# A change to a kernel

A Trainium2 kernel in Tile for eight cores. Each change is traced through the code before it is run; then its result is given, and at the end why.

## The inputs

From the reference program:

~~~python
D_MODEL = 1024
BATCH = 1
SEQ = 1024
DEPTH = 2
H_DN = 4
DK_DN = 128
DV_DN = 128
DN_CONV = 4
DN_CHUNK = 64
H_FOX = 4
D_FOX = 128
D_DIFF = 64
H_DIFF = D_MODEL // (2 * D_DIFF)
ROPE_THETA = 10000.0
Q_BLOCK = 128
D_FF = 128 * ((8 * D_MODEL // 3 + 127) // 128)
FFN_CONV = 3
EPS = 1e-6
N_EVEN = (DEPTH + 1) // 2
N_ODD = DEPTH // 2
DN_QKV = H_DN * (2 * DK_DN + DV_DN)
EV_SIZES = (DN_QKV, H_DN * DV_DN, H_DN, H_DN, H_FOX * D_FOX, H_FOX * D_FOX, H_FOX * D_FOX, H_FOX)
EV_IN = DN_QKV + H_DN * DV_DN + 2 * H_DN + 3 * H_FOX * D_FOX + H_FOX
OD_IN = 3 * D_MODEL
kernel_name = 'hybrid_deltanet_fox_diffattn_convffn'
_drawn_inputs = setup_float32
def setup_float32(seed: int = 0) -> dict:
    key = jax.random.key(0)
    ks = jax.random.split(key, 20)
    f32 = jnp.float32
    nrm = lambda kk, shape, scale: jax.random.normal(kk, shape, f32) * scale
    dt = jnp.exp(jax.random.uniform(ks[5], (N_EVEN, H_DN), f32, math.log(1e-3), math.log(1e-1)))
    return {
        'x': nrm(ks[0], (BATCH, SEQ, D_MODEL), 1.0),
        'ev_norm_w': 1.0 + nrm(ks[1], (N_EVEN, D_MODEL), 0.02),
        'ev_w_in': nrm(ks[2], (N_EVEN, D_MODEL, EV_IN), D_MODEL ** -0.5),
        'dn_conv_w': nrm(ks[3], (N_EVEN, DN_CONV, DN_QKV), DN_CONV ** -0.5),
        'dn_a_log': jnp.log(jax.random.uniform(ks[4], (N_EVEN, H_DN), f32, 1.0, 16.0)),
        'dn_dt_bias': dt + jnp.log(-jnp.expm1(-dt)),
        'dn_norm_w': 1.0 + nrm(ks[6], (N_EVEN, DV_DN), 0.02),
        'fox_f_bias': 2.0 + nrm(ks[7], (N_EVEN, H_FOX), 0.5),
        'ev_w_out': nrm(ks[8], (N_EVEN, D_MODEL, D_MODEL), D_MODEL ** -0.5),
        'od_norm_w': 1.0 + nrm(ks[9], (N_ODD, D_MODEL), 0.02),
        'od_w_in': nrm(ks[10], (N_ODD, D_MODEL, OD_IN), D_MODEL ** -0.5),
        'diff_lambda': nrm(ks[11], (N_ODD, 4, D_DIFF), 0.1),
        'diff_subln_w': 1.0 + nrm(ks[12], (N_ODD, 2 * D_DIFF), 0.02),
        'od_w_out': nrm(ks[13], (N_ODD, D_MODEL, D_MODEL), D_MODEL ** -0.5),
        'ffn_norm_w': 1.0 + nrm(ks[14], (DEPTH, D_MODEL), 0.02),
        'ffn_w_up': nrm(ks[15], (DEPTH, D_MODEL, 2 * D_FF), D_MODEL ** -0.5),
        'ffn_conv_w': nrm(ks[16], (DEPTH, FFN_CONV, D_FF), FFN_CONV ** -0.5),
        'ffn_conv_b': nrm(ks[17], (DEPTH, D_FF), 0.02),
        'ffn_w_down': nrm(ks[18], (DEPTH, D_FF, D_MODEL), D_FF ** -0.5),
        'final_norm_w': 1.0 + nrm(ks[19], (D_MODEL,), 0.02),
    }
def setup_float32(seed=0):
    import zlib
    import numpy as np
    out = dict(_drawn_inputs(seed))
    spreads = {}
    factors = {'dn_norm_w': 5.028,
     'od_norm_w': 3.233,
     'diff_subln_w': 6.279,
     'ffn_norm_w': 2.696,
     'ffn_conv_b': 4.001,
     'final_norm_w': 2.837}
    for name, (base, spread) in spreads.items():
        noise = np.random.default_rng([zlib.crc32(name.encode()), seed]).standard_normal(out[name].shape)
        drawn = base * np.exp(spread * noise) if base else spread * noise
        out[name] = __import__('jax').numpy.asarray(drawn.astype(out[name].dtype))
    for name, factor in factors.items():
        out[name] = (out[name] * factor).astype(out[name].dtype)
    return out
def setup_inputs():
    return {k: jnp.asarray(v).astype(jnp.bfloat16) for k, v in setup_float32(0).items()}
~~~

## The kernel

This version passes the check below. Parts that the changes do not touch are left out, as marked.

~~~python
import math
import numpy as np
from concourse import bass, mybir
BF = mybir.dt.bfloat16
F16 = mybir.dt.float16
F32 = mybir.dt.float32
ALU = mybir.AluOpType
AF = mybir.ActivationFunctionType
AX = mybir.AxisListType.X
RG = [list(range(8))]
D = 1024
FF = 2816
FC = FF // 8
EPS = 1e-6
NEG = -1.0e9
LAMBDA_INIT = 0.8 - 0.6 * math.exp(-0.3)
DBG = None
def input_shard_spec():
    return {"x": (None, ("core_a", "core_b", "hbm"), None)}
def _bf16(a):
    import ml_dtypes
    return np.ascontiguousarray(a).astype(ml_dtypes.bfloat16)
def _constants():
# ... lines 24 to 43 left out
    cs = np.concatenate([np.tile(np.cos(ang), (4, 1)), np.tile(np.sin(ang), (4, 1))], axis=1)
# ... lines 45 to 50 left out
class _Gate:
    def __init__(self, tc):
        self.tc = tc
    def __call__(self, dma, behind, order_only=False):
        self.tc.add_manual_dep(
            dma.ins,
            behind.ins.name,
            mybir.DependencyInfo(
                mybir.DependencyClass.NoSync if order_only else mybir.DependencyClass.Sync, mybir.DependencyReason.DATA
            ),
            reason="load window",
        )
        return dma
def kernel(tc, ins, outs):
    nc = tc.nc
    out = outs[0]
    V, S, G, T, SY = nc.vector, nc.scalar, nc.gpsimd, nc.tensor, nc.sync
# ... lines 68 to 75 left out
    gate = _Gate(tc)
    from contextlib import ExitStack
    with ExitStack() as st:
        P = st.enter_context(tc.sbuf_pool(name="persist", bufs=1))
        W = st.enter_context(tc.sbuf_pool(name="work", bufs=2))
# ... lines 81 to 83 left out
        PSA = stA.enter_context(tc.psum_pool(name="psuma", bufs=1))
        def psa(name="a", dt=F32, shape=(128, 512)):
            return PSA.tile(list(shape), dt, name=name, tag="a", bufs=4)
        def dump(ap):
            n = ap.free_size()
            dt_ = P.tile([128, n], BF, name="dbgt")
            V.tensor_copy(out=dt_[:], in_=ap)
            SY.dma_start(out=out[0].rearrange("(p a) d -> p (a d)", p=128)[:, 0:n], in_=dt_[:])
        epsd = P.tile([128, 1], F32, name="epsd")
        V.memset(epsd[:], EPS)
        warm_t = P.tile([128, 1], F32, name="warm_t")
        def act_table(func, after):
            n = after.shape[0]
            S.activation(out=warm_t[0:n, :], in_=after, func=func, scale=0.0, bias=epsd[0:n, :])
        def bcast(cc, k, sendt, recvt, **kw):
            cc.remote_dma_broadcast_einops(recvt, sendt, remote_sem=cc.sems[k], **kw)
            cc.wait_inc(cc.sems[k], 16, acquire=[recvt])
        expo = P.tile([128, 2, 8], F32, name="expo")
        V.memset(expo[:, 0, :], -0.5)
        V.memset(expo[:, 1, :], 0.5)
        def power(dst, src, a):
            return G.tensor_tensor(out=dst, in0=src, in1=expo[:, a, 0 : src.free_size()], op=ALU.pow)
        def inv_sqrt(dst, src):
            V.tensor_scalar(out=dst, in0=src, scalar1=EPS, scalar2=None, op0=ALU.add)
            return power(dst, dst, 0)
        def rstd_of(parts, n):
            ss = W.tile([128, 4], F32, name="ss", tag="ss")
            junk = W.tile([128, 512], F16, name="junk", tag="junk", bufs=1)
            for a, ap in enumerate(parts):
                m = ap.free_size()
                S.activation(
                    out=junk[:, 0:m], in_=ap, func=AF.Square, scale=n**-0.5, accum_out=ss[:, a : a + 1]
                )
            if len(parts) == 2:
                V.tensor_tensor(out=ss[:, 0:1], in0=ss[:, 0:1], in1=ss[:, 1:2], op=ALU.add)
            inv_sqrt(ss[:, 3:4], ss[:, 0:1])
            return ss[:, 3:4]
        def norm_t(xap, widx, name, ps):
            r = rstd_of([xap[:, 0:512], xap[:, 512:1024]], D)
            hn = W.tile([128, D], F16, name="hnrow", tag="hnrow", bufs=1)
            hT = W.tile([128, 8, 128], F16, name="hT" + name, tag="hT", bufs=1)
            V.tensor_scalar(out=hn[:, 0:512], in0=xap[:, 0:512], scalar1=r, scalar2=None, op0=ALU.mult)
            S.activation(out=hn[:, 512:1024], in_=xap[:, 512:1024], func=AF.Copy, scale=r)
            for g in range(2):
                p = ps("tp", F16, (128, 4, 128))
                for k in range(4):
                    T.transpose(p[:, k, :], hn[:, 512 * g + 128 * k : 512 * g + 128 * k + 128], ident)
                scale_t(hT, p, widx, 4 * g, 4)
            return hT, hn
        def scale_t(hT, p, widx, k0, n):
            V.tensor_tensor(
                out=hT[:, k0 : k0 + n, :],
                in0=p[:, 0:n, :],
                in1=nw[:, widx, k0 : k0 + n].unsqueeze(2).to_broadcast([128, n, 128]),
                op=ALU.mult,
            )
        def out_proj(steps, wt, pc, widx=None, ps=None, pieces=None):
# ... lines 141 to 150 left out
            rr = W.tile([128, 8, 132], F16, name="rr", tag="rr", bufs=1)
            x16 = W.tile([128, D], F16, name="x16", tag="hnrow", bufs=1)
            hT = W.tile([128, 8, 128], F16, name="hT", tag="hT", bufs=1)
            ss = W.tile([128, 4], F32, name="ss", tag="ss")
            junk = W.tile([128, 512], F16, name="junk", tag="junk", bufs=1)
# ... lines 156 to 178 left out
            def send_rstd(ps, func, behind):
                rs = W.tile([128, 132], F16, name="rs", tag="rs", bufs=1)
# ... lines 181 to 192 left out
        def half_mm(c, grp, wt, pc, count, done):
            for l_, r_ in grp:
                T.matmul(pc[c], lhsT=l_, rhs=wt(r_, c), start=(done[c] == 0), stop=(done[c] == count[c] - 1))
                done[c] += 1
        def gather_hn(cc, hT, ts):
            for g in range(4):
                bcast(cc, g, hT[:, 2 * g : 2 * g + 2, :], ts[g], repeat="R p k f -> S p R k f")
        def hn_tiles(pieces):
            hn = [W.tile([128, 8, 2, 128], F16, name=f"hn{g}", tag=f"hn{g}", bufs=1)[:] for g in range(2)]
            if len(pieces) == 3:
                return hn + [W.tile([128, 8, 4, 128], F16, name="hn2", tag="hn2", bufs=1)[:]]
            tail = W.tile([128, 2, 8, 2, 128], F16, name="hn2", tag="hn2", bufs=1)
            return hn + [tail[:, 0], tail[:, 1]]
        def at_k(hn, k):
            for t in hn:
                if k < t.shape[2]:
                    return t[:, :, k, :]
                k -= t.shape[2]
        def proj(outs_, hn, wfn, ks=range(8)):
            last = None
            for k in ks:
                for c, ap in outs_:
                    last = T.matmul(
                        ap, lhsT=wfn(k), rhs=at_k(hn, k)[:, 4 * c : 4 * c + 4, :], start=(k == 0), stop=(k == 7)
                    )
            return last
        def warm(p, n, src):
            for _ in range(n):
                T.matmul(p, lhsT=ident, rhs=src, start=True, stop=True)
        xb = L0.tile([128, 3 + D], BF, name="xb", tag="pad", bufs=2)[:, 0:D]
        SY.dma_start(out=xb, in_=ins["x"][0])
        c16 = P.tile([128, 1280], F16, name="c16")
# ... lines 225 to 227 left out
        nw = P.tile([128, 4, 8], BF, name="nw")
        SY.dma_start(out=nw[:, 0, :], in_=ins["ev_norm_w"][0].rearrange("(k p) -> p k", p=128))
        evw = ins["ev_w_in"][0].rearrange("(k p) c -> p k c", p=128)
        w12 = L0.tile([128, 8, 12], BF, name="w12")
        SY.dma_start(out=w12[:, :, 0:8], in_=evw[:, :, 2048:2056])
        SY.dma_start(out=w12[:, :, 8:12], in_=evw[:, :, 3592:3596])
        brow = L0.tile([128, 12], BF, name="brow")
# ... lines 235 to 237 left out
        wqkv = L0.tile([128, 8, 3, 128], BF, name="wqkv")
        def load_qkv(a):
            return SY.dma_start(
                out=wqkv[:, :, a, :], in_=evw[:, :, bass.ds(head * 128 + half * 2056 + 512 * a, 128)]
            )
        cbf = P.tile([128, 512], BF, name="cbf")
        idbf, neg_incl, neg_qk, onesbf = (cbf[:, 128 * a : 128 * a + 128] for a in range(4))
        SY.dma_start(out=cbf[:], in_=cbf_d[:, :])
        c32 = P.tile([128, 384], F32, name="c32")
# ... lines 247 to 249 left out
        cwt = L0.tile([128, 3, 4], BF, name="cwt")
# ... lines 251 to 254 left out
        alog = L0.tile([128, 4], BF, name="alog")
        SY.dma_start(out=alog[:], in_=ins["dn_a_log"][0].partition_broadcast(128))
        x32 = P.tile([128, D], F32, name="x32")
        hT0, hrow = norm_t(xb, 0, "0", psa)
        hn = hn_tiles((2, 2, 2, 2))
        gall = L0.tile([128, 8, 12], F32, name="gall")
        with tc.collective(replica_groups=RG, shared_outs=[*hn, gall[:]], sems=5) as cc:
# ... lines 262 to 266 left out
            gt = L0.tile([128, 3, 12], F32, name="gt")
            V.tensor_tensor(out=gt[:, 0, :], in0=pg[:], in1=brow[:], op=ALU.add)
            V.tensor_scalar(out=gt[:, 0, 0:4], in0=gt[:, 0, 0:4], scalar1=-1.0, scalar2=None, op0=ALU.mult)
            V.tensor_scalar(out=gt[:, 0, 8:12], in0=gt[:, 0, 8:12], scalar1=-1.0, scalar2=None, op0=ALU.mult)
# ... lines 271 to 273 left out
        V.tensor_copy(out=x32[:], in_=xb)
        def ld(**kw):
            return gate(SY.dma_start(**kw), gs_i)
        gate(load_qkv(0), gs_i)
        ld(out=c16[:, 128:1280], in_=c16_d[:, 128:1280])
        gate(load_qkv(2), gs_i)
        wz = L0.tile([128, 8, 512], BF, name="wz")
        ld(out=wz[:], in_=evw[:, :, 1536:2048])
        dnw = L0.tile([128, 128], BF, name="dnw")
        ld(out=dnw[:], in_=ins["dn_norm_w"][0].partition_broadcast(128))
        for a, nm_ in ((1, "ffn_norm_w"), (2, "od_norm_w"), (3, "ffn_norm_w")):
            ld(out=nw[:, a, :], in_=ins[nm_][a // 3 if a != 2 else 0].rearrange("(k p) -> p k", p=128))
        def load_wout(src, behind):
            t = P.tile([128, 8, D], BF, name="wout", tag="wout")
            s = src.rearrange("(k p) n -> p k n", p=128)
            for g in range(2):
                gate(SY.dma_start(out=t[:, 4 * g : 4 * g + 4, :], in_=s[:, 4 * g : 4 * g + 4, :]), behind)
            return t
        def load_wup(i, behind):
            t = P.tile([128, 8, 2, FC], BF, name="wup", tag="wup")
            src = ins["ffn_w_up"][i].rearrange("(k p) c -> p k c", p=128)
            for g in range(2):
                gate(SY.dma_start(out=t[:, :, g, :], in_=src[:, :, bass.ds(pid * FC + g * FF, FC)]), behind)
            return t
        def load_ffn_small(i, behind):
            cw = W.tile([128, 3, 4], BF, name="fcw", tag="fcw")
            src = ins["ffn_conv_w"][i].rearrange("t c -> c t")
            cb = ins["ffn_conv_b"][i].unsqueeze(1)
            for t in range(3):
                n = 128 if t < 2 else 96
                gate(SY.dma_start(out=cw[0:n, t, 0:3], in_=src[bass.ds(pid * FC + t * 128, n), :]), behind)
                gate(SY.dma_start(out=cw[0:n, t, 3:4], in_=cb[bass.ds(pid * FC + t * 128, n), :]), behind)
            return cw
        def load_wdown(i, behind):
            t = P.tile([128, 8, 3, D], BF, name="wdown", tag="wdown")
            src = ins["ffn_w_down"][i].rearrange("(r q) n -> q r n", r=8)
            for a in range(3):
                n = 128 if a < 2 else 96
                for g in range(2):
                    gate(
                        SY.dma_start(
                            out=t[0:n, 4 * g : 4 * g + 4, a, :], in_=src[128 * a : 128 * a + n, 4 * g : 4 * g + 4]
                        ),
                        behind,
                    )
            return t
# ... lines 320 to 324 left out
        osend = L0.tile([128, 8, 128], F16, name="osend")
        orx = L0.tile([128, 8, 128], F16, name="orx")
        kcol = gt[:, 1, 0:1]
        def gate_col(A, a):
            t = A.tile([128, 8], F32, name=f"gate{a}")
            V.tensor_copy(out=t[:], in_=gall[:, :, bass.ds(head + 4 * a, 1)].squeeze(2))
            return t
        def proj_v(dst, hn, wfn, ps, rr=None):
            for g in range(2):
                p = ps("pv", F32, (128, 4, 128))
                for b in range(4):
                    for k in range(8):
                        T.matmul(
                            p[:, b, :], lhsT=at_k(hn, k)[:, 4 * g + b, :], rhs=wfn(k), start=(k == 0), stop=(k == 7)
                        )
                if rr is None:
                    S.activation(out=dst[:, 4 * g : 4 * g + 4, :], in_=p[:], func=AF.Copy)
                else:
                    for b in range(4):
                        S.activation(
                            out=dst[:, 4 * g + b, :], in_=p[:, b, :], func=AF.Copy, scale=rr[:, 4 * g + b : 4 * g + b + 1]
                        )
        zs = L0.tile([128, 4, 128], F16, name="zs")
        def z_gate(A, ps, behind=None):
            pz = ps("pz")
            for k in range(8):
                T.matmul(pz[:], lhsT=hT0[:, k, :], rhs=wz[:, k, :], start=(k == 0), stop=(k == 7))
            zt = A.tile([128, 512], F32, name="zt")
            S.activation(out=zt[:], in_=pz[:], func=AF.Tanh, scale=0.5)
            first = V.scalar_tensor_tensor(
                out=zs[:].rearrange("p a b -> p (a b)"), in0=zt[:], scalar=1.0, in1=pz[:], op0=ALU.add, op1=ALU.mult
            )
            if behind is not None:
                gate(first, behind, order_only=True)
            V.scalar_tensor_tensor(
                out=zs[:], in0=zs[:], scalar=0.5, in1=dnw[:].unsqueeze(1).to_broadcast([128, 4, 128]), op0=ALU.mult, op1=ALU.mult
            )
        def deltanet():
            with ExitStack() as sa:
                A = sa.enter_context(tc.sbuf_pool(name="dn", bufs=1))
                PS0 = sa.enter_context(tc.psum_pool(name="psumd", bufs=1))
                def psc(name="c", dt=F32, shape=(128, 512)):
                    return PS0.tile(list(shape), dt, name=name, tag="c", bufs=2)
                def pse(name="e", dt=F32, shape=(128, 512)):
                    return PS0.tile(list(shape), dt, name=name, tag="e", bufs=3)
                def psf(name="f", dt=F32, shape=(128, 512)):
                    return PS0.tile(list(shape), dt, name=name, tag="f", bufs=3)
                gbeta = gate_col(A, 0)
                gdt = gate_col(A, 1)
                pk_ = [psf(f"pdn{c}") for c in range(2)]
                proj([(0, pk_[0][:]), (1, pk_[1][:])], hn, lambda k: wqkv[:, k, 1, :])
                cwf = A.tile([128, 3, 4], F32, name="cwf")
                V.tensor_copy(out=cwf[:], in_=cwt[:])
                dg = A.tile([128, 3, 4, 128], BF, name="dg", tag="dg")
                def diag(a, behind=None):
                    for t in range(4):
                        d_ = V.tensor_scalar(
                            out=dg[:, a, t, :], in0=idbf, scalar1=cwf[:, a, t : t + 1], scalar2=0.5, op0=ALU.mult, op1=ALU.mult
                        )
                        if behind is not None:
                            gate(d_, behind, order_only=True)
                def silu_half(dst, p):
                    th = A.tile([128, 512], F32, name="th", tag="th", bufs=2)
                    S.activation(out=th[:], in_=p, func=AF.Tanh)
                    return V.scalar_tensor_tensor(out=dst, in0=th[:], scalar=1.0, in1=p, op0=ALU.add, op1=ALU.mult)
                conv_mm = {}
                def conv_silu(a, p, norm, hook=None):
                    pad = A.tile([128, 3 + D], F16, name=f"pad{a}", tag="pad", bufs=2)
                    V.memset(pad[:, 0:3], 0.0)
                    sil = A.tile([128, D], F16, name=f"sil{a}")
                    for c in range(2):
                        sl = slice(512 * c, 512 * c + 512)
                        S.activation(out=pad[:, 3 + 512 * c : 515 + 512 * c], in_=p[c][:], func=AF.Copy)
                        pc = psf("pconv")
                        for t in range(4):
                            conv_mm[a, c] = T.matmul(
# ... lines 401 to 406 left out
                        if hook:
                            hook(c)
                        silu_half(sil[:, sl], pc[:])
                        if norm is not None:
                            sq = A.tile([128, 512], BF, name="sq", tag="sq", bufs=2)
                            V.tensor_tensor(out=sq[:], in0=sil[:, sl], in1=sil[:, sl], op=ALU.mult)
                            pn = pse("pn", F32, (128, 4))
                            for b in range(4):
                                T.matmul(
# ... lines 416 to 421 left out
                            V.tensor_scalar(
                                out=norm[:, 0, 4 * c : 4 * c + 4], in0=pn[:], scalar1=EPS, scalar2=None, op0=ALU.add
                            )
                            if a == 1:
                                cs4 = slice(4 * c, 4 * c + 4)
                                V.reciprocal(out=ecol[:, 4, cs4], in_=norm[:, 0, cs4])
                                V.tensor_tensor(out=ecol[:, 4, cs4], in0=ecol[:, 4, cs4], in1=ecol[:, 3, cs4], op=ALU.mult)
                    return sil
                Zps = {}
                def fill_zp(l):
                    Zps[l] = A.tile([128, 8, 128], F16, name=f"Zp{l}", tag="Zp", bufs=4)
                    G.tensor_copy(out=Zps[l][:], in_=ident.unsqueeze(1).to_broadcast([128, 8, 128]))
                for l in range(1, 5):
                    fill_zp(l)
                act_table(AF.Tanh, kcol)
                diag(1)
                ea = A.tile([128, 4], F32, name="ea")
                S.activation(out=ea[:], in_=alog[:], func=AF.Exp)
                ecol = A.tile([128, 6, 8], F32, name="ecol")
                S.activation(out=ecol[:, 3, :], in_=gbeta[:], func=AF.Exp)
                nk = A.tile([128, 3, 8], F32, name="nk")
                nq = A.tile([128, 1, 8], F32, name="nq")
                col = A.tile([128, 4, 8], F32, name="col")
                hl = A.tile([128, 2, 8], F16, name="hl")
                hl_i = []
                E = [A.tile([128, 4, 128], F16, name=f"E{g}") for g in range(2)]
# ... lines 448 to 484 left out
                def front(c):
                    if c == 0:
                        gate_sums()
                    else:
                        for g in range(2):
                            decay(E[g], g, neg_incl)
                kT = conv_silu(1, pk_, nk, front)
                AT = A.tile([128, 8, 128], F16, name="AT")
                Kbg = A.tile([128, 8, 256], F16, name="Kbg")
                KDQ = A.tile([128, 8, 256], F16, name="KDQ")
                for g in range(2):
# ... lines 496 to 500 left out
                    if g == 1:
                        kk = A.tile([128, 4, 128], F16, name="kk")
# ... lines 503 to 512 left out
                X = A.tile([128, 8, 128], F16, name="X")
                XT = A.tile([128, 8, 128], F16, name="XT")
                zp_i = {}
                def level(l):
                    s = 1 << l
                    ATls = A.tile([128, 8, 128], F16, name="ATl", tag="ATl", bufs=4)
# ... lines 519 to 525 left out
                    for g in range(2):
# ... lines 527 to 534 left out
                        def ev(t, odd):
                            return t[:, bs, :].rearrange("p b (n two s) -> p (b n) two s", two=2, s=s)[:, :, odd, :]
                        def ev1(t, b, odd):
                            return t[:, 4 * g + b, :].rearrange("p (n two s) -> p n two s", two=2, s=s)[:, :, odd, :]
# ... lines 539 to 556 left out
                        for b in range(4):
                            T.matmul(
                                px[:, 1, 64 * b : 64 * b + 64],
                                lhsT=Zp[:, 4 * g + b, :],
                                rhs=ev1(XT, b, 1),
                                start=True,
                                stop=True,
                            )
                        if l < 6:
                            S.activation(out=ev(X, 0), in_=px[:, 0, :].rearrange("p (bn s) -> p bn s", s=s), func=AF.Copy)
                        S.activation(out=ev(XT, 1), in_=px[:, 1, :].rearrange("p (bn s) -> p bn s", s=s), func=AF.Copy)
                for l in range(7):
                    level(l)
                    if l in (1, 2):
                        fill_zp(l + 4)
                for a, src in ((0, col[:, 0, :]), (1, col[:, 2, :]), (2, col[:, 1, :])):
                    S.activation(out=ecol[:, a, :], in_=src, func=AF.Exp)
                QgT = A.tile([128, 8, 128], F16, name="QgT")
                def k_part(g):
                    bs = slice(4 * g, 4 * g + 4)
                    p = pse("tpk", F16, (128, 4, 128))
                    for b in range(4):
                        T.transpose(p[:, b, :], kT[:, 512 * g + 128 * b : 512 * g + 128 * b + 128], ident)
                    for dst, a in ((Kbg, 0), (KDQ, 1)):
                        V.tensor_tensor(
                            out=dst[:, bs, 0:128], in0=p[:], in1=ecol[:, a, bs].unsqueeze(2).to_broadcast([128, 4, 128]), op=ALU.mult
                        )
                def v_part(g):
                    bs = slice(4 * g, 4 * g + 4)
                    p = pse("tpv", F16, (128, 4, 128))
                    for b in range(4):
                        T.transpose(p[:, b, :], vT[:, 512 * g + 128 * b : 512 * g + 128 * b + 128], ident)
                    V.tensor_tensor(
                        out=Kbg[:, bs, 128:256], in0=p[:], in1=nk[:, 2, bs].unsqueeze(2).to_broadcast([128, 4, 128]), op=ALU.mult
                    )
                def qk_part(g):
                    bs = slice(4 * g, 4 * g + 4)
                    V.tensor_tensor(
                        out=QgT[:, bs, :],
                        in0=qT[:, 512 * g : 512 * g + 512].rearrange("p (b c) -> p b c", b=4),
                        in1=eqs[g][:],
                        op=ALU.mult,
                    )
                    pq = pse("pqk", F32, (128, 4, 128))
                    for b in range(4):
                        sl = slice(512 * g + 128 * b, 512 * g + 128 * b + 128)
                        T.matmul(pq[:, b, :], lhsT=kT[:, sl], rhs=qT[:, sl], start=True, stop=True)
                    V.tensor_tensor(out=KDQ[:, bs, 128:256], in0=pq[:], in1=Er[g][:], op=ALU.mult)
                for a in (1, 2):
                    power(nk[:, a, :], nk[:, 0, :], a - 1)
                for dst, a in ((1, 1), (5, 3)):
                    e_ = V.tensor_tensor(out=ecol[:, dst, :], in0=ecol[:, a, :], in1=nk[:, 1, :], op=ALU.mult)
                    gate(e_, zp_i[1], order_only=True)
                for g in range(2):
                    k_part(g)
                eqs = [A.tile([128, 4, 128], F16, name=f"eq{g}") for g in range(2)]
                Er = [A.tile([128, 4, 128], F16, name=f"Er{g}") for g in range(2)]
                for g in range(2):
                    decay(eqs[g][:], g)
                    G.tensor_tensor(
                        out=Er[g][:], in0=E[g][:], in1=nk[:, 1, 4 * g : 4 * g + 4].unsqueeze(2).to_broadcast([128, 4, 128]), op=ALU.mult
                    )
                diag(0, hl_i[0])
                diag(2, hl_i[0])
                for a in (0, 2):
                    p = [psf(f"pdn{c}") for c in range(2)]
                    for c in range(2):
                        proj([(c, p[c][:])], hn, lambda k: wqkv[:, k, a, :])
                    if a == 0:
                        qT = conv_silu(0, p, nq)
                        for g in range(2):
                            qk_part(g)
                    else:
                        vT = conv_silu(2, p, None)
                        for g in range(2):
                            v_part(g)
                WU = A.tile([128, 8, 256], F16, name="WU")
                MT = A.tile([128, 8, 128], F16, name="MT")
                PT = A.tile([128, 8, 128], F16, name="PT")
                for g in range(4):
                    p = psc("pwu", F32, (128, 2, 256))
                    for b in range(2):
                        T.matmul(p[:, b, 0:256], lhsT=XT[:, 2 * g + b, :], rhs=Kbg[:, 2 * g + b, :], start=True, stop=True)
                    bs = slice(2 * g, 2 * g + 2)
                    if g % 2:
                        V.tensor_tensor(
                            out=WU[:, bs, :], in0=p[:], in1=ecol[:, 5, bs].unsqueeze(2).to_broadcast([128, 2, 256]), op=ALU.mult
                        )
                    else:
                        for b in range(2):
                            S.activation(
                                out=WU[:, 2 * g + b, :], in_=p[:, b, :], func=AF.Copy, scale=ecol[:, 5, 2 * g + b : 2 * g + b + 1]
                            )
                    p2 = pse("pmp", F32, (128, 2, 256))
                    for b in range(2):
                        T.matmul(p2[:, b, :], lhsT=WU[:, 2 * g + b, 0:128], rhs=KDQ[:, 2 * g + b, :], start=True, stop=True)
                    S.activation(out=MT[:, bs, :], in_=p2[:, :, 0:128], func=AF.Copy, scale=-1.0)
                    V.tensor_tensor(out=PT[:, bs, :], in0=QgT[:, bs, :], in1=p2[:, :, 128:256], op=ALU.subtract)
                S16 = A.tile([128, 8, 128], F16, name="S16")
                S32 = A.tile([128, 2, 128], F32, name="S32")
                sq = A.tile([128, 128], F16, name="osq", tag="osq", bufs=2)
                so = A.tile([128, 3, 8], F32, name="so")
                po = [pse("po", F32, (128, 4, 128)) for _ in range(2)]
                for b in range(8):
                    o_ = po[b // 4][:, b % 4, :]
                    if b < 7:
                        p = psc("pst", F32, (128, 128))
                        T.matmul(p[:], lhsT=KDQ[:, b, 0:128], rhs=WU[:, b, 128:256], start=True, stop=(b == 0))
                        if b > 0:
                            T.matmul(p[:], lhsT=MT[:, b, :], rhs=S16[:, b, :], start=False, stop=True)
                            V.scalar_tensor_tensor(
                                out=S16[:, b + 1, :], in0=S32[:, b % 2, :], scalar=ecol[:, 2, b : b + 1], in1=p[:], op0=ALU.mult, op1=ALU.add
                            )
                            upd = V.scalar_tensor_tensor(
                                out=S32[:, (b + 1) % 2, :], in0=S32[:, b % 2, :], scalar=ecol[:, 2, b : b + 1], in1=p[:], op0=ALU.mult, op1=ALU.add
                            )
                        else:
                            V.tensor_copy(out=S16[:, 1, :], in_=p[:])
                            S.activation(out=S32[:, 1, :], in_=p[:], func=AF.Copy)
                    if b > 0:
                        T.matmul(o_, lhsT=PT[:, b, :], rhs=S16[:, b, :], start=True, stop=False)
                    T.matmul(o_, lhsT=KDQ[:, b, 128:256], rhs=WU[:, b, 128:256], start=(b == 0), stop=True)
                    S.activation(out=sq[:], in_=o_, func=AF.Square, scale=128.0**-0.5, accum_out=so[:, 0, b : b + 1])
                    if b in (4, 6, 7):
                        bs = {4: slice(0, 4), 6: slice(4, 6), 7: slice(6, 8)}[b]
                        gate(
                            V.scalar_tensor_tensor(
                                out=so[:, 1, bs], in0=nq[:, 0, bs], scalar=128.0 * EPS, in1=so[:, 0, bs], op0=ALU.mult, op1=ALU.add
                            ),
                            upd,
                            order_only=True,
                        )
                        power(so[:, 2, bs], so[:, 1, bs], 0)
                z_gate(A, psf, upd)
                for b0, n in ((0, 4), (4, 2), (6, 2)):
                    bs = slice(b0, b0 + n)
                    gate(
                        V.tensor_tensor(
                            out=osend[:, bs, :],
                            in0=po[b0 // 4][:, b0 % 4 : b0 % 4 + n, :],
                            in1=so[:, 2, bs].unsqueeze(2).to_broadcast([128, n, 128]),
                            op=ALU.mult,
                        ),
                        upd,
                        order_only=True,
                    )
        def fox():
            with ExitStack() as sa:
                A = sa.enter_context(tc.sbuf_pool(name="fox", bufs=1))
                PS0 = sa.enter_context(tc.psum_pool(name="psumx", bufs=1))
                def psf(name="f", dt=F32, shape=(128, 512)):
                    return PS0.tile(list(shape), dt, name=name, tag="f", bufs=4)
                def pst0(name="t", dt=F32, shape=(128, 512)):
                    return PS0.tile(list(shape), dt, name=name, tag="t", bufs=2)
                def pso(name="o", dt=F32, shape=(128, 128)):
                    return PS0.tile(list(shape), dt, name=name, tag="o", bufs=2)
                glf = gate_col(A, 2)
                act_table(AF.Exp, kcol)
                kfT = A.tile([128, D], F16, name="kfT")
                qfT = A.tile([128, D], F16, name="qfT")
                for a, dst, sc in ((1, kfT, 1.0), (0, qfT, 128.0 ** -0.5)):
                    pp = [psf("pqk") for _ in range(2)]
                    proj([(c, pp[c][:]) for c in range(2)], hn, lambda k: wqkv[:, k, a, :])
                    for c in range(2):
                        S.activation(out=dst[:, 512 * c : 512 * c + 512], in_=pp[c][:], func=AF.Copy, scale=sc)
                ex = A.tile([128, 8], F32, name="ex")
                V.memset(ex[:, 0:1], 0.0)
                for b in range(7):
                    V.tensor_tensor(out=ex[:, b + 1 : b + 2], in0=ex[:, b : b + 1], in1=glf[:, b : b + 1], op=ALU.add)
                pcs = psf("pcf", F32, (128, 8))
                T.matmul(pcs[:], lhsT=ucum, rhs=glf[:], start=True, stop=False)
                T.matmul(pcs[:], lhsT=ones32, rhs=ex[:], start=False, stop=True)
                ccol = A.tile([128, 8], F32, name="ccol")
                V.tensor_copy(out=ccol[:], in_=pcs[:])
                crow = A.tile([128, 8, 128], F32, name="crow")
                for g in range(2):
                    p = psf("prow", F32, (128, 4, 128))
                    for b in range(4):
                        T.matmul(
                            p[:, b, :],
                            lhsT=ccol[:, 4 * g + b : 4 * g + b + 1].to_broadcast([128, 128]),
                            rhs=id32,
                            start=True,
                            stop=True,
                        )
                    S.activation(out=crow[:, 4 * g : 4 * g + 4, :], in_=p[:], func=AF.Copy)
                vf = A.tile([128, 8, 128], F16, name="vf")
                proj_v(vf, hn, lambda k: wqkv[:, k, 2, :], psf)
                crowf = crow[:].rearrange("p a b -> p (a b)")
                mx = A.tile([128, 8, 2], F32, name="mx")
                nm = A.tile([128, 8], F32, name="nm")
                den = A.tile([128, 2, 8], F32, name="den")
                for i in range(7, -1, -1):
                    N = 128 * (i + 1)
                    qs = qfT[:, 128 * i : 128 * i + 128]
                    nch = (N + 511) // 512
                    scr = A.tile([128, D], F32, name="scr", tag="scr", bufs=2)
                    for ch in range(nch):
                        n0, n1 = 512 * ch, min(512 * ch + 512, N)
                        n = n1 - n0
                        p = psf("pmx")
                        T.matmul(p[:, 0:n], lhsT=qs, rhs=kfT[:, n0:n1], start=True, stop=(n1 != N))
                        if n1 == N:
                            T.matmul(p[:, n - 128 : n], lhsT=idbf, rhs=neg_qk, start=False, stop=True)
                        V.tensor_tensor_reduce(
                            out=scr[:, n0:n1],
                            in0=p[:, 0:n],
                            in1=crowf[:, n0:n1],
                            scale=1.0,
                            scalar=-3.0e38,
                            op0=ALU.subtract,
                            op1=ALU.max,
                            accum_out=mx[:, i, ch : ch + 1],
# ... lines 770 to 773 left out
                    PF = A.tile([128, D], F16, name="PF", tag="PF", bufs=2)
# ... lines 775 to 782 left out
                    PFT = A.tile([128, 8, 128], F16, name="PFT", tag="PFT", bufs=2)
                    S.activation(out=PFT[:, 0 : i + 1, :], in_=pt[:, 0 : i + 1, :], func=AF.Copy)
                    p = pso("pof")
                    for j in range(i + 1):
                        T.matmul(p[:], lhsT=vf[:, j, :], rhs=PFT[:, j, :], start=(j == 0), stop=(j == i))
                    S.activation(out=osend[:, i, :], in_=p[:], func=AF.Copy)
                    if i == 4:
                        z_gate(A, psf)
        with tc.If(half == 0) as cmp:
            deltanet()
        with cmp.Else():
            fox()
        with tc.collective(replica_groups=RG, shared_outs=[orx[:]], sems=1) as cc:
            bcast(cc, 0, osend[:], orx[:], rearrange="R p S f -> S p R f")
        if DBG == "osend":
            dump(osend[:].rearrange("p a b -> p (a b)")); return
        PS1 = st.enter_context(tc.psum_pool(name="psum1", bufs=1))
        def pss(name="s", dt=F32, shape=(128, 512)):
            return PS1.tile(list(shape), dt, name=name, tag="s", bufs=5)
        def pst(name="t", dt=F32, shape=(128, 512)):
            return PS1.tile(list(shape), dt, name=name, tag="t", bufs=3)
        oh = orx[:].rearrange("p (h e) f -> p h e f", e=2)
        warm(pss("warm")[:], 6, osend[:, 4:8, :])
        og = L0.tile([128, 4, 128], F16, name="og")
        V.tensor_tensor(out=og[:], in0=zs[:], in1=oh[:, :, 0, :], op=ALU.mult)
        ogT = L0.tile([128, 4, 128], F16, name="ogT")
        p = pst("pog", F16, (128, 4, 128))
        for h in range(4):
            T.transpose(p[:, h, :], og[:, h, :], ident)
        V.tensor_copy(out=ogT[:], in_=p[:])
        def wo0(r, c):
            return wout0[:, r, 512 * c : 512 * c + 512]
        gof = [(oh[:, h, 1, :], 4 + h) for h in range(4)]
        gdn = [(ogT[:, h, :], h) for h in range(4)]
        hnrr = out_proj(
            [(0, gof), (1, gof), (0, gdn), (1, gdn)], wo0, [pst("pout")[:], pst("pout")[:]], widx=1, ps=pss, pieces=(2, 2, 4)
        )
        if DBG == "x1":
            dump(x32[:]); return
        def ffn(i, wup, cw, wdown, hnrr, on_gather=None, widx=None):
            fst = ExitStack()
            FP = fst.enter_context(tc.sbuf_pool(name=f"ffn{i}", bufs=2))
            cf = FP.tile([128, 3, 4], F32, name="fcf", tag="fcf")
# ... lines 826 to 830 left out
            hr = [FP.tile([128, 8, 128], F16, name=f"hr{t}", tag=f"hr{t}", bufs=1) for t in range(3)]
            gact = []
            pgs = [[pss("pgate") for _ in range(2)] for _ in range(2)] + [[pss("pgate"), pst("pgate")]]
            def gate_mm(t, ks):
                return proj(
                    [(c, pgs[t][c][0 : tm[t], :]) for c in range(2)],
                    hn,
                    lambda k: wup[:, k, 0, 128 * t : 128 * t + tm[t]],
                    ks=ks,
                )
            for g in range(2):
                for t in range(3):
                    behind = gate_mm(t, range(2 * g, 2 * g + 2))
            if on_gather:
                on_gather(behind)
            send_rstd(pst, AF.Silu, behind)
            for t in range(3):
                gate_mm(t, range(4, 8))
            with tc.collective(replica_groups=RG, shared_outs=[h[:] for h in hr], sems=3) as cc:
                for t in range(3):
                    m = tm[t]
                    gp = FP.tile([128, 2 + D], F16, name="gp", tag="gp")
                    V.memset(gp[:, 0:2], 0.0)
                    a2 = FP.tile([128, D], F16, name="a2", tag="a2")
# ... lines 855 to 861 left out
                    S.activation(
                        out=a2[0:m, :], in_=gp[0:m, 2 : 2 + D], func=AF.Identity, scale=cf[0:m, t, 2:3], bias=cf[0:m, t, 3:4]
                    )
                    t1 = FP.tile([128, D], F16, name="t1", tag="t1")
                    t0 = FP.tile([128, D], F16, name="t0", tag="t0")
                    S.activation(out=t1[0:m, :], in_=gp[0:m, 1 : 1 + D], func=AF.Copy, scale=cf[0:m, t, 1:2])
                    V.tensor_scalar(out=t0[0:m, :], in0=gp[0:m, 0:D], scalar1=cf[0:m, t, 0:1], scalar2=None, op0=ALU.mult)
                    V.tensor_tensor(out=t1[0:m, :], in0=t1[0:m, :], in1=a2[0:m, :], op=ALU.add)
                    V.tensor_tensor(out=t1[0:m, :], in0=t1[0:m, :], in1=t0[0:m, :], op=ALU.add)
                    ga = FP.tile([128, D], F16, name=f"ga{t}", tag=f"ga{t}", bufs=1)
                    S.activation(out=ga[0:m, :], in_=t1[0:m, :], func=AF.Silu)
# ... lines 873 to 876 left out
                for t in range(3):
                    m = tm[t]
                    hm = FP.tile([128, 8, 128], F16, name="hm", tag="hm")
                    if t == 2:
                        V.memset(hm[96:128, :, :], 0.0)
                    for c in range(2):
                        p = pst("pval") if t == 0 else pss("pval")
                        proj(
                            [(c, p[0:m, :])],
# ... lines 886 to 907 left out
        MID = st.enter_context(tc.sbuf_pool(name="mid", bufs=1))
        wat = MID.tile([128, 8, 3, 128], BF, name="wat")
        odw = ins["od_w_in"][0].rearrange("(k p) c -> p k c", p=128)
        cs = MID.tile([128, 2048], F16, name="cs")
        lamv = MID.tile([128, 4, 64], BF, name="lamv")
        subw = MID.tile([128, 2], BF, name="subw")
        finw = MID.tile([128, D], BF, name="finw")
        wout1 = None
        def load_mid(behind):
            nonlocal wout1
            for a in (1, 0, 2):
                gate(SY.dma_start(out=wat[:, :, a, :], in_=odw[:, :, bass.ds(pid * 128 + D * a, 128)]), behind)
            gate(SY.dma_start(out=cs[:], in_=cs_d[:, :]), behind)
            gate(SY.dma_start(out=lamv[:], in_=ins["diff_lambda"][0].partition_broadcast(128)), behind)
            gate(SY.dma_start(out=subw[:, 0:1], in_=ins["diff_subln_w"][0].unsqueeze(1)), behind)
            gate(SY.dma_start(out=finw[:], in_=ins["final_norm_w"][:].partition_broadcast(128)), behind)
            wout1 = load_wout(ins["od_w_out"][0], behind)
# ... lines 925 to 930 left out
        fins = [L1.tile([128, D], F16, name=f"rope{a}") for a in range(2)]
# ... lines 932 to 940 left out
        csr = L1.tile([128, 2, 8, 128], F16, name="csr")
# ... lines 942 to 946 left out
        for a in (1, 0):
            fin = fins[a]
            raw = L1.tile([128, D], F16, name="raw", tag="raw", bufs=2)
            tt = L1.tile([128, D], F16, name="ropet", tag="ropet", bufs=2)
# ... lines 951 to 964 left out
        prd = L1.tile([128, 2, 64], F32, name="prd")
        lv = lamv[:].rearrange("p (a two) d -> p a two d", two=2)
        gate(V.tensor_tensor(out=prd[:], in0=lv[:, :, 0, :], in1=lv[:, :, 1, :], op=ALU.mult), roped)
        lam = L1.tile([128, 4], F32, name="lam")
        V.tensor_reduce(out=lam[:, 0:2], in_=prd[:], axis=AX, op=ALU.add)
        S.activation(out=lam[:, 0:2], in_=lam[:, 0:2], func=AF.Exp)
        V.tensor_tensor(out=lam[:, 2:3], in0=lam[:, 1:2], in1=lam[:, 0:1], op=ALU.subtract)
        V.tensor_scalar(out=lam[:, 2:3], in0=lam[:, 2:3], scalar1=-LAMBDA_INIT, scalar2=None, op0=ALU.add)
        subf = L1.tile([128, 1], F32, name="subf")
        gate(V.tensor_scalar(out=subf[:], in0=subw[:, 0:1], scalar1=1.0 - LAMBDA_INIT, scalar2=None, op0=ALU.mult), roped)
        kT2, qT2 = qk2
        v2 = L1.tile([128, 8, 128], F16, name="v2")
        rcol = L1.tile([128, 8], F32, name="rcol")
        V.tensor_copy(out=rcol[:], in_=rr[:, :, 128])
# ... lines 979 to 981 left out
        orc = L1.tile([128, 8, 128], F16, name="orc")
        oall = L1.tile([128, 8, 128], F32, name="oall")
        mx2 = L1.tile([128, 8, 2, 2], F32, name="mx2")
        rat = L1.tile([128, 8], F32, name="rat")
        nm2 = L1.tile([128, 8, 2], F32, name="nm2")
        dn2 = L1.tile([128, 8, 2, 2], F32, name="dn2")
        V.memset(dn2[:], 0.0)
        ds2 = L1.tile([128, 8, 2], F32, name="ds2")
        rd2 = L1.tile([128, 8, 2], F32, name="rd2")
        sso = L1.tile([128, 3, 8], F32, name="sso")
        for i in range(7, -1, -1):
            qs = slice(128 * i, 128 * i + 128)
            N = 128 * (i + 1)
            nch = (N + 511) // 512
            E = L1.tile([128, 2, D], F16, name="E", tag="E", bufs=2)
# ... lines 997 to 1046 left out
            PdT = L1.tile([128, 8, 128], F16, name="PdT", tag="PdT", bufs=2)
# ... lines 1048 to 1054 left out
            osq = L1.tile([128, 128], F16, name="osq", tag="osq", bufs=2)
            S.activation(out=osq[:], in_=po2[:], func=AF.Square, scale=rd2[:, i, 0:1], accum_out=sso[:, 0, i : i + 1])
            V.tensor_scalar(out=oall[:, i, :], in0=po2[:], scalar1=rd2[:, i, 0:1], scalar2=None, op0=ALU.mult)
        V.tensor_scalar(out=sso[:, 1, :], in0=sso[:, 0, :], scalar1=1.0 / 128, scalar2=None, op0=ALU.mult)
        inv_sqrt(sso[:, 2, :], sso[:, 1, :])
        on = L1.tile([128, 8, 128], F16, name="on")
        onT = L1.tile([128, 8, 128], F16, name="onT")
# ... lines 1062 to 1092 left out
        yo = W.tile([128, D], BF, name="yo", tag="hnrow", bufs=1)
        fo = out[0].rearrange("(r p) d -> p r d", p=128)
        ygs = [W.tile([128, 8, 256], BF, name=f"yg{g}", tag=f"hn{g}", bufs=1)[:] for g in range(2)]
        tail = W.tile([128, 2, 8, 256], BF, name="yg2", tag="hn2", bufs=1)
# ... lines 1097 to 1107 left out
~~~

## The check

Each version is built for the chip and then run in the instruction-level simulator with its race detector on. The run must end, and the outputs must be finite and agree with the reference within bounds. A version can fail by a data race, a semaphore race, a deadlock, NaN or inf, wrong values, a read of memory that it has not written, or a refusal by the build. The simulator fills memory that was never written with NaN and refuses most reads of bytes that still belong to an earlier tile. Tile gives a tile its slot at its first write; tiles of one tag take their slots in the order in which the code first writes them, while other ready work may be reordered; a deadlock over slots is found when the kernel is built.

## Change 1, to the kernel above

~~~diff
--- before.py
+++ after.py
@@ -345,10 +345,14 @@
                             out=dst[:, 4 * g + b, :], in_=p[:, b, :], func=AF.Copy, scale=rr[:, 4 * g + b : 4 * g + b + 1]
                         )
         zs = L0.tile([128, 4, 128], F16, name="zs")
-        def z_gate(A, ps, behind=None):
+        def z_gate(A, ps, behind=None, pe_behind=None):
+            dnh = A.tile([128, 128], F16, name="dnh")
+            G.tensor_scalar(out=dnh[:], in0=dnw[:], scalar1=0.5, scalar2=None, op0=ALU.mult)
             pz = ps("pz")
             for k in range(8):
-                T.matmul(pz[:], lhsT=hT0[:, k, :], rhs=wz[:, k, :], start=(k == 0), stop=(k == 7))
+                mm = T.matmul(pz[:], lhsT=hT0[:, k, :], rhs=wz[:, k, :], start=(k == 0), stop=(k == 7))
+                if pe_behind is not None:
+                    gate(mm, pe_behind, order_only=True)
             zt = A.tile([128, 512], F32, name="zt")
             S.activation(out=zt[:], in_=pz[:], func=AF.Tanh, scale=0.5)
             first = V.scalar_tensor_tensor(
@@ -356,9 +360,7 @@
             )
             if behind is not None:
                 gate(first, behind, order_only=True)
-            V.scalar_tensor_tensor(
-                out=zs[:], in0=zs[:], scalar=0.5, in1=dnw[:].unsqueeze(1).to_broadcast([128, 4, 128]), op0=ALU.mult, op1=ALU.mult
-            )
+            G.tensor_tensor(out=zs[:], in0=zs[:], in1=dnh[:].unsqueeze(1).to_broadcast([128, 4, 128]), op=ALU.mult)
         def deltanet():
             with ExitStack() as sa:
                 A = sa.enter_context(tc.sbuf_pool(name="dn", bufs=1))
@@ -633,43 +635,51 @@
                 WU = A.tile([128, 8, 256], F16, name="WU")
                 MT = A.tile([128, 8, 128], F16, name="MT")
                 PT = A.tile([128, 8, 128], F16, name="PT")
-                for g in range(4):
-                    p = psc("pwu", F32, (128, 2, 256))
-                    for b in range(2):
-                        T.matmul(p[:, b, 0:256], lhsT=XT[:, 2 * g + b, :], rhs=Kbg[:, 2 * g + b, :], start=True, stop=True)
-                    bs = slice(2 * g, 2 * g + 2)
-                    if g % 2:
-                        V.tensor_tensor(
-                            out=WU[:, bs, :], in0=p[:], in1=ecol[:, 5, bs].unsqueeze(2).to_broadcast([128, 2, 256]), op=ALU.mult
-                        )
-                    else:
+                for g in range(2):
+                    bs = slice(4 * g, 4 * g + 4)
+                    for part in range(2):
+                        sl = slice(128 * part, 128 * part + 128)
+                        p = psc("pwu", F32, (128, 4, 128))
+                        for b in range(4):
+                            T.matmul(p[:, b, :], lhsT=XT[:, 4 * g + b, :], rhs=Kbg[:, 4 * g + b, sl], start=True, stop=True)
+                        if part == 1:
+                            V.tensor_tensor(
+                                out=WU[:, bs, sl], in0=p[:], in1=ecol[:, 5, bs].unsqueeze(2).to_broadcast([128, 4, 128]), op=ALU.mult
+                            )
+                        else:
+                            for b in range(4):
+                                S.activation(
+                                    out=WU[:, 4 * g + b, sl], in_=p[:, b, :], func=AF.Copy, scale=ecol[:, 5, 4 * g + b : 4 * g + b + 1]
+                                )
+                    for h in range(2):
+                        bs = slice(4 * g + 2 * h, 4 * g + 2 * h + 2)
+                        p2 = pse("pmp", F32, (128, 2, 256))
                         for b in range(2):
-                            S.activation(
-                                out=WU[:, 2 * g + b, :], in_=p[:, b, :], func=AF.Copy, scale=ecol[:, 5, 2 * g + b : 2 * g + b + 1]
-                            )
-                    p2 = pse("pmp", F32, (128, 2, 256))
-                    for b in range(2):
-                        T.matmul(p2[:, b, :], lhsT=WU[:, 2 * g + b, 0:128], rhs=KDQ[:, 2 * g + b, :], start=True, stop=True)
-                    S.activation(out=MT[:, bs, :], in_=p2[:, :, 0:128], func=AF.Copy, scale=-1.0)
-                    V.tensor_tensor(out=PT[:, bs, :], in0=QgT[:, bs, :], in1=p2[:, :, 128:256], op=ALU.subtract)
+                            bb = 4 * g + 2 * h + b
+                            T.matmul(p2[:, b, :], lhsT=WU[:, bb, 0:128], rhs=KDQ[:, bb, :], start=True, stop=True)
+                        S.activation(out=MT[:, bs, :], in_=p2[:, :, 0:128], func=AF.Copy, scale=-1.0)
+                        V.tensor_tensor(out=PT[:, bs, :], in0=QgT[:, bs, :], in1=p2[:, :, 128:256], op=ALU.subtract)
                 S16 = A.tile([128, 8, 128], F16, name="S16")
                 S32 = A.tile([128, 2, 128], F32, name="S32")
                 sq = A.tile([128, 128], F16, name="osq", tag="osq", bufs=2)
                 so = A.tile([128, 3, 8], F32, name="so")
+                pst_mm = None
                 po = [pse("po", F32, (128, 4, 128)) for _ in range(2)]
                 for b in range(8):
                     o_ = po[b // 4][:, b % 4, :]
                     if b < 7:
                         p = psc("pst", F32, (128, 128))
-                        T.matmul(p[:], lhsT=KDQ[:, b, 0:128], rhs=WU[:, b, 128:256], start=True, stop=(b == 0))
+                        mm = T.matmul(p[:], lhsT=KDQ[:, b, 0:128], rhs=WU[:, b, 128:256], start=True, stop=(b == 0))
+                        pst_mm = mm if b == 1 else pst_mm
                         if b > 0:
                             T.matmul(p[:], lhsT=MT[:, b, :], rhs=S16[:, b, :], start=False, stop=True)
-                            V.scalar_tensor_tensor(
+                            upd = V.scalar_tensor_tensor(
                                 out=S16[:, b + 1, :], in0=S32[:, b % 2, :], scalar=ecol[:, 2, b : b + 1], in1=p[:], op0=ALU.mult, op1=ALU.add
                             )
-                            upd = V.scalar_tensor_tensor(
-                                out=S32[:, (b + 1) % 2, :], in0=S32[:, b % 2, :], scalar=ecol[:, 2, b : b + 1], in1=p[:], op0=ALU.mult, op1=ALU.add
-                            )
+                            if b < 6:
+                                V.scalar_tensor_tensor(
+                                    out=S32[:, (b + 1) % 2, :], in0=S32[:, b % 2, :], scalar=ecol[:, 2, b : b + 1], in1=p[:], op0=ALU.mult, op1=ALU.add
+                                )
                         else:
                             V.tensor_copy(out=S16[:, 1, :], in_=p[:])
                             S.activation(out=S32[:, 1, :], in_=p[:], func=AF.Copy)
@@ -687,7 +697,8 @@
                             order_only=True,
                         )
                         power(so[:, 2, bs], so[:, 1, bs], 0)
-                z_gate(A, psf, upd)
+                z_gate(A, psf, upd, pst_mm)
+                warm(psf("warm")[:], 8, S16[:, 4:8, :])
                 for b0, n in ((0, 4), (4, 2), (6, 2)):
                     bs = slice(b0, b0 + n)
                     gate(
@@ -802,7 +813,6 @@
         def pst(name="t", dt=F32, shape=(128, 512)):
             return PS1.tile(list(shape), dt, name=name, tag="t", bufs=3)
         oh = orx[:].rearrange("p (h e) f -> p h e f", e=2)
-        warm(pss("warm")[:], 6, osend[:, 4:8, :])
         og = L0.tile([128, 4, 128], F16, name="og")
         V.tensor_tensor(out=og[:], in0=zs[:], in1=oh[:, :, 0, :], op=ALU.mult)
         ogT = L0.tile([128, 4, 128], F16, name="ogT")
~~~

### Trace

1. Hunks in order.
 a. `z_gate` gains `pe_behind`, a tile `dnh` (128×128 F16, 256 bytes per partition, pool `A`), a GpSimd `tensor_scalar`, and an order-only edge on the eight `pz` matmuls.
 b. The last product into `zs` moves from `V.scalar_tensor_tensor` to `G.tensor_tensor` with `dnh`.
 c. The `WU` loop becomes 2 groups × 2 column halves, with `pwu` as [128, 4, 128] (tag "c"). `pmp` (tag "e") is made twice per group.
 d. The state loop records `pst_mm` at b = 1, names the `S16` update `upd`, and skips the `S32` write at b = 6.
 e. `z_gate(A, psf, upd, pst_mm)` is followed by 8 warm matmuls reading `S16[:, 4:8, :]` into a tag "f" tile.
 f. The six warm matmuls on `osend` after the branch go.

2. `dnh`: who writes it before the read? `G.tensor_scalar(out=dnh[:], in0=dnw[:], scalar1=0.5, ...)` fills all 128 columns. `dnw` is filled by `ld(out=dnw[:], ...)` before the branch. Both operands lie in SBUF, so the rule that GpSimd has no PSUM access is not touched. bf16 times 0.5 at magnitudes near 5 fits F16 without loss, since F16 has more mantissa bits. `z_gate` runs once per branch (in `fox` only at `i == 4`), so the single slot is written once.

3. `G.tensor_tensor(out=zs[:], in0=zs[:], in1=dnh[:].unsqueeze(1).to_broadcast([128, 4, 128]), ...)`: shapes are [128, 4, 128] on all three. A broadcast `in1` on GpSimd already occurs for `Er`. The value is (tanh+1)·pz·(0.5·dnw), the same product as before.

4. Does the engine change lose an order? `first` on VectorE writes `zs`, and GpSimd now reads it, so a semaphore is needed. Tile tracks the access to `zs` and emits the wait; the same holds for the later `V.tensor_tensor(out=og[:], in0=zs[:], ...)`. The Trainium skill warns that one Pool instruction may read stale bytes that another Q7 core wrote in the preceding Pool instruction. Here `dnh` and `zs` are read on the partitions they were written on, so each core sees its own 16 partitions, and Tile tracks the dependency besides. The in-place form reads and writes equal addresses element by element.

5. `fox` calls `z_gate(A, psf)`: both gates are None, and `if pe_behind is not None` skips the edge. The name `mm` is always bound.

6. `WU` loop, g = 0, part 0: `p[:, b, :]` for b = 0..3 takes `XT[:, b]` and `Kbg[:, b, 0:128]`. The tile is 4·128·4 = 2048 bytes, one bank. Each matmul has `start=True, stop=True` on its own 128 columns, so cleared bits cost nothing: none accumulates. ScalarE writes `WU[:, 0..3, 0:128]` with scale `ecol[:, 5, b]`. Part 1: columns 128:256, and VectorE multiplies by `ecol[:, 5, 0:4]` broadcast to [128, 4, 128]; `WU[:, 0:4, 128:256]` has that shape. Only one tensor input is in PSUM.
 h = 0: bs = 0:2, bb = 0, 1; h = 1: bs = 2:4, bb = 2, 3. g = 1, h = 1: bs = 6:8, bb = 6, 7. All eight blocks of `WU`, `MT` and `PT` are written once. The inner `bs` is rebound after both parts have used the outer one, and the next g resets it.

7. Can the slots lock? Tag "c" has 2: pwu(0,0), pwu(0,1), pwu(1,0), pwu(1,1), then seven `pst`. pwu(1,0) waits only until one of the first two is free, by ScalarE's four copies of pwu(0,0) or by VectorE's product from pwu(0,1), and neither needs a later tile. Tag "e" has 3: four `pmp`, then the two `po`. The `pmp` tiles are freed by the `MT` and `PT` reads; `po[1]` is first written at b = 4. Nothing after `po` asks for an "e" slot. Banks are 2+3+3 = 8, unchanged.

8. State loop. b = 0: `S16[1]` and `S32[1]` are written. b = 1 reads `S32[1]`, writes `S16[2]` and `S32[0]`. b = 5 reads `S32[1]`, writes `S16[6]` and `S32[0]`. b = 6 reads `S32[0]`, writes `S16[7]`, and skips `S32[1]`. Does anyone read `S32[1]` after that? At b = 7 the block under `if b < 7` does not run, so no reader remains. `if b < 6` therefore drops a dead write.

9. `upd` is now the earlier of the two VectorE instructions. Gates at b = 4, 6, 7 are order-only on the same engine, pointing at instructions already traced (`S16[5]`, `S16[7]`, `S16[7]`). Data dependencies of `so`, `po` and `osend` are carried by Tile's own tracking, so a weaker order anchor removes no needed wait.

10. `pst_mm`: at b = 1 it is bound to the `KDQ`/`WU` matmul, earlier in program order than every `pz` matmul. Could the edge close a cycle? That matmul needs `KDQ`, `WU` and a "c" slot; none needs `pz` or an "f" slot held by it. `pz` needs an "f" slot. In the last conv round the tag runs pdn0, pdn1, pconv0, pconv1, pz, warm over three slots: `pz` and warm each take a slot that one of the four tiles before `pz` has freed. Their readers produce `vT`, which `Kbg` and so `WU` already need. The rest of `conv_silu` is partly left out, but these waits lie upstream in the printed lines. No cycle.

11. Warm reads `S16[:, 4:8, :]`: block 4 is written at b = 3, 5 at b = 4, 6 at b = 5, 7 at b = 6. The unwritten block 0 is outside the slice. Operands: `ident` and `S16`, the latter F16, with 512 columns into 2048 bytes. The output is never read; each matmul starts afresh, in order on TensorE, in a bank of its own tile.

12. Removed warm: it read `osend` and wrote a "s" tile that nobody read. The waits it carried guarded only itself. `pss` has one fewer tile, which eases its tag. The `bcast` of `osend` keeps its own dependencies.

13. Space: one tile of 256 bytes per branch; growth is small and the total cannot be formed from the printed lines.

14. Weighing: nothing found is a fault. The riskiest new access is the warm read of `S16[:, 4:8, :]`, closed by `out=S16[:, b + 1, :]` for b = 3..6; next is the skipped `S32` write, closed by `if b < 7`. A small doubt remains over slot order in the reworked loop and the moved GpSimd work. The forecast is a pass.

Verdict before the run: it passes the check (chance of passing: 90 in 100).

### Result

The version passed the check.

## Why change 1 passed

A near version read memory that it had not written, or went out of bounds:

~~~text
concourse.bass_interp.WorkerFailure: Worker process crashed during simulation: 1 (exit code 1), 3 (exit code 1), 5 (exit code 1), 7 (exit code 1)
Worker 1 raised RuntimeError: Attempt to read data for sbuf tensor S16_880 (id: 93) accessed memory that's partially uninitialized
(The other workers' errors are in this exception's `raised`, and on stderr.)
~~~

From that version to this one:

~~~diff
--- before.py
+++ after.py
@@ -699,5 +699,5 @@
                         power(so[:, 2, bs], so[:, 1, bs], 0)
                 z_gate(A, psf, upd, pst_mm)
-                warm(psf("warm")[:], 8, S16[:, 0:4, :])
+                warm(psf("warm")[:], 8, S16[:, 4:8, :])
                 for b0, n in ((0, 4), (4, 2), (6, 2)):
                     bs = slice(b0, b0 + n)
~~~

The easiest place to break is the added `warm(psf("warm")[:], 8, S16[:, 4:8, :])`, because `S16` is only partly written.

The writers are `V.tensor_copy(out=S16[:, 1, :], in_=p[:])` at b = 0 and `out=S16[:, b + 1, :]` for b = 1 to 6. They fill blocks 1 to 7. Nothing writes block 0, since the state before the first block is zero and the code skips its matmuls under `if b > 0`. The slice 4:8 is written at b = 3, 4, 5 and 6, all earlier in the code, and Tile's tracking orders the read behind those writes.

The near version read `S16[:, 0:4, :]`, which holds block 0. Its message names `S16_880` as "partially uninitialized", which fits one unwritten block beside three written ones. The slice is the only line that differs. The four workers in the message likely are those that took the `deltanet` arm, the only one with an `S16`.

The rule comes from the check and the message: for filler matmuls such as these, a read of unwritten memory fails even when, as here, nobody reads the warm tile that receives it.

The dropped `S32` write is safe as well. The b = 6 update would have filled `S32[:, 1, :]`, and its readers sit under `if b < 7`. What either version does on a chip is not run.

The trace in hindsight. The forecast was right. Step 11 decided it: it lists the writer of each of blocks 4 to 7, at b = 3 to 6, and states that block 0 is unwritten and outside the slice. That is exactly what separates this version from the near one.

Step 10 rested in part on the left-out lines of `conv_silu`. The pass settles for the checker its doubt over a cycle through `pst_mm`, the slot order that step 14 left open, and the move of the `zs` product to GpSimd. Step 13 formed no space total; the build shows that `dnh` fits.

To carry over. When filler matmuls are pointed at a new source, list which blocks of that tile the loops write and check the slice against them, even if the filler's result is never read.
